# A change to a kernel

A Trainium2 kernel in Tile. Each change is traced through the code before it is run; then its result is given, and at the end why.

## The inputs

From the reference program:

~~~python
D_MODEL = 1024
BATCH = 1
SEQ = 256
DEPTH = 2
ATT_HEADS = 8
ATT_HEAD_DIM = 64
ATT_WIDTH = ATT_HEADS * ATT_HEAD_DIM
POOL_GROUPS = 4
POOL_GROUP_DIM = 64
POOL_WIDTH = POOL_GROUPS * POOL_GROUP_DIM
POOL_WINDOWS = (2, 4, 8, 16)
HGRN_HEADS = 4
HGRN_KEY_DIM = 64
HGRN_VAL_DIM = 64
HGRN_WIDTH = HGRN_HEADS * HGRN_KEY_DIM
MIX_WIDTH = ATT_WIDTH + POOL_WIDTH + HGRN_HEADS * HGRN_VAL_DIM
DILATED_GROUPS = ((128, 1), (512, 4), (2048, 16))
NUM_BUCKETS = 32
MAX_DISTANCE = 1024
HGRN_CHUNK = 64
D_FF = 2816
IN_SPLITS = (ATT_WIDTH, ATT_WIDTH, ATT_WIDTH, POOL_WIDTH,
             HGRN_WIDTH, HGRN_HEADS * HGRN_VAL_DIM, HGRN_WIDTH, HGRN_WIDTH,
             HGRN_HEADS * HGRN_VAL_DIM)
IN_COLS = sum(IN_SPLITS)
EPS = 1e-6
NEG = -1e30
kernel_name = "hybrid_dilated_pool_hgrn2_encoder"
_drawn_inputs = setup_inputs
def setup_inputs(seed: int = 0) -> dict:
    key = jax.random.key(seed)
    ks = jax.random.split(key, 20)
    nrm = lambda k, shape, sc: jax.random.normal(k, shape, jnp.float32) * sc
    return {
        "x": nrm(ks[0], (BATCH, SEQ, D_MODEL), 1.0),
        "ffn1_norm": 1.0 + nrm(ks[1], (DEPTH, D_MODEL), 0.1),
        "ffn1_w_gate": nrm(ks[2], (DEPTH, D_MODEL, D_FF), D_MODEL ** -0.5),
        "ffn1_w_up": nrm(ks[3], (DEPTH, D_MODEL, D_FF), D_MODEL ** -0.5),
        "ffn1_w_down": nrm(ks[4], (DEPTH, D_FF, D_MODEL), D_FF ** -0.5),
        "mix_norm": 1.0 + nrm(ks[5], (DEPTH, D_MODEL), 0.1),
        "w_in": nrm(ks[6], (DEPTH, D_MODEL, IN_COLS), D_MODEL ** -0.5),
        "q_norm": 1.0 + nrm(ks[7], (DEPTH, ATT_HEADS, ATT_HEAD_DIM), 0.1),
        "k_norm": 1.0 + nrm(ks[8], (DEPTH, ATT_HEADS, ATT_HEAD_DIM), 0.1),
        "rel_bias": nrm(ks[9], (NUM_BUCKETS, ATT_HEADS), 0.5),
        "pool_w": nrm(ks[10], (DEPTH, POOL_GROUPS, POOL_GROUP_DIM, POOL_GROUP_DIM), POOL_GROUP_DIM ** -0.5),
        "pool_scale": 1.0 + nrm(ks[11], (DEPTH, POOL_WIDTH), 0.1),
        "hgrn_lb_logits": nrm(ks[12], (2, DEPTH, HGRN_WIDTH), 1.0),
        "hgrn_norm": 1.0 + nrm(ks[13], (DEPTH, HGRN_VAL_DIM), 0.1),
        "w_out": nrm(ks[14], (DEPTH, MIX_WIDTH, D_MODEL), MIX_WIDTH ** -0.5),
        "ffn2_norm": 1.0 + nrm(ks[15], (DEPTH, D_MODEL), 0.1),
        "ffn2_w_gate": nrm(ks[16], (DEPTH, D_MODEL, D_FF), D_MODEL ** -0.5),
        "ffn2_w_up": nrm(ks[17], (DEPTH, D_MODEL, D_FF), D_MODEL ** -0.5),
        "ffn2_w_down": nrm(ks[18], (DEPTH, D_FF, D_MODEL), D_FF ** -0.5),
    }
def setup_inputs(seed=0):
    import zlib
    import numpy as np
    out = dict(_drawn_inputs(seed))
    spreads = {}
    factors = {'q_norm': 4.349, 'k_norm': 4.621}
    for name, (base, spread) in spreads.items():
        noise = np.random.default_rng([zlib.crc32(name.encode()), seed]).standard_normal(out[name].shape)
        drawn = base * np.exp(spread * noise) if base else spread * noise
        out[name] = __import__('jax').numpy.asarray(drawn.astype(out[name].dtype))
    for name, factor in factors.items():
        out[name] = (out[name] * factor).astype(out[name].dtype)
    return out
~~~

## The kernel

This version passes the check below.

~~~python
from contextlib import ExitStack
import numpy as np
import concourse.bass as bass
import concourse.tile as tile
from concourse import mybir
F32 = mybir.dt.float32
F32R = mybir.dt.float32r
U8 = mybir.dt.uint8
AF = mybir.ActivationFunctionType
ALU = mybir.AluOpType
PSUM = bass.MemoryType.PSUM
DRAM = bass.MemoryType.DRAM
P = 128
D = 1024
T = 256
KC = D // P
DFF = 2816
NB = DFF // 256
DEPTH = 2
EPS = 1e-6
NEG = -1e30
LEVELS = (1, 2, 4, 8, 16, 32, 64)
C_GAIN = 0
C_QG = 48
C_KG = 56
C_PS = 64
C_HN = 68
C_LB = 70
C_PW = 78
N_PRM = C_PW + 512
K_ID = 0
K_BO = 128
K_NSEL = 256
K_EPS = 257
K_ONE = 258
K_CNT = 260
N_CST = K_CNT + 512
HALF = 1024
IN_NAMES = ("hq", "zp", "q0", "q1", "k0", "k1", "hi", "v0", "v1", "hg")
TOKEN_MAJOR = ("hi", "v0", "v1")
LOOK = 4
FFN_HALVES = 6 * NB
IN_HALVES = 24
OUT_HALVES = 8
N_HALVES = DEPTH * (2 * FFN_HALVES + IN_HALVES + OUT_HALVES)
class Trunk:
    def __init__(self, ctx, tc, x_in, wall, prm_in, rel_in, cst_in, cst2_in, msk_in, y_out):
        self.tc, self.nc = tc, tc.nc
        self.wall, self.y_out = wall, y_out
        nc = self.nc
        pool = lambda name, bufs=1, **k: ctx.enter_context(tc.tile_pool(name=name, bufs=bufs, **k))
        self.cp = pool("const")
        self.stg = pool("stage", 4)
        self.whl = pool("whl", LOOK + 1)
        self.xp = pool("xp")
        self.wk = pool("wk", 2)
        self.mx = pool("mx")
        self.pg = pool("pg", 4, space=PSUM)
        self.py = pool("py", 4, space=PSUM)
        self.dr = pool("dr", space=DRAM)
        self.stage_t, self.split_t = {}, {}
        self.n_dma = 0
        self.n_split = 0
        self.cur = 0
        self.x = self.cp.tile([P, KC, T], F32, name="x")
        self.prm = self.cp.tile([P, N_PRM], F32, name="prm")
        self.cst = self.cp.tile([P, N_CST], F32, name="cst")
        self.msk = self.cp.tile([P, len(LEVELS), P], U8, name="msk")
        self.ones = self.cp.tile([P, P], F32, name="ones")
        self.bias = self.cp.tile([P, 2, 8, T], F32, name="bias")
        self.reset = self.cp.tile([P, 16, 64], F32, name="reset")
        self.lbc = self.cp.tile([P, 3, 4], F32, name="lbc")
        self.qgs = self.cp.tile([P, 8], F32, name="qgs")
        xr = x_in.rearrange("p (k t) -> p k t", k=KC)
        for j in range(4):
            nc.sync.dma_start(self.x[:, 2 * j:2 * j + 2, :], xr[:, 2 * j:2 * j + 2, :])
        nc.scalar.dma_start(self.prm, prm_in)
        nc.scalar.dma_start(self.cst, cst_in)
        self.feed_dma(0)
        self.ident = self.cst[:, K_ID:K_ID + P]
        self.bones = self.cst[:, K_BO:K_BO + P]
        self.eps = self.cst[:, K_EPS:K_EPS + 1]
        self.one = self.cst[:, K_ONE:K_ONE + 1]
        nc.vector.memset(self.ones, 1.0)
        self.rel_in, self.cst2_in, self.msk_in = rel_in, cst2_in, msk_in
    def feed_dma(self, upto):
        nc = self.nc
        while self.n_dma <= min(upto, N_HALVES - 1):
            t = self.stg.tile([P, HALF], F32, tag="stage", name="stage")
            nc.sync.dma_start(t, self.wall[self.n_dma])
            self.stage_t[self.n_dma] = t
            self.n_dma += 1
    def feed_split(self, upto):
        nc = self.nc
        while self.n_split <= min(upto, N_HALVES - 1):
            i = self.n_split
            self.feed_dma(i)
            st = self.stage_t.pop(i)
            hi = self.whl.tile([P, HALF], F32R, tag="hi", name="whi")
            lo = self.whl.tile([P, HALF], F32R, tag="lo", name="wlo")
            nc.scalar.activation(hi, st, AF.Copy)
            nc.vector.tensor_tensor(lo, st, hi.bitcast(F32), op=ALU.subtract)
            self.split_t[i] = (hi, lo)
            self.n_split += 1
    def ahead(self, i):
        self.feed_dma(i + LOOK + 4)
        self.feed_split(i + LOOK)
    def mm3(self, out, wh, wl, ah, al, start, stop):
        nc = self.nc
        nc.tensor.matmul(out, lhsT=wh, rhs=ah, start=start, stop=False, skip_group_check=True)
        nc.tensor.matmul(out, lhsT=wh, rhs=al, start=False, stop=False, skip_group_check=True)
        nc.tensor.matmul(out, lhsT=wl, rhs=ah, start=False, stop=stop, skip_group_check=True)
    def half(self, i, n):
        hi, lo = self.split_t[i]
        v = lambda t: t.rearrange("p (k c) -> p k c", k=n)
        return v(hi), v(lo)
    def proj_pair(self, i0, accs, mid=None):
        self.ahead(i0)
        ws = [self.half(i0 + n, KC) for n in range(4)]
        order = [(kc, n) for kc in range(4) for n in range(4)] + [(kc, n) for n in range(4) for kc in range(4, KC)]
        for kc, n in order:
            if (kc, n) == (KC - 1, 1) and mid is not None:
                mid()
            wh, wl = ws[n]
            self.mm3(accs[n // 2][:, n % 2, :], wh[:, kc, :], wl[:, kc, :], self.xh[:, kc, :], self.xl[:, kc, :],
                     start=(kc == 0 and n % 2 == 0), stop=(kc == KC - 1 and n % 2 == 1))
    def proj_half(self, i, acc, c):
        self.ahead(i)
        wh, wl = self.half(i, KC)
        for kc in range(KC):
            self.mm3(acc[:, c, :], wh[:, kc, :], wl[:, kc, :], self.xh[:, kc, :], self.xl[:, kc, :],
                     start=(kc == 0 and c == 0), stop=(kc == KC - 1 and c == 1))
    def tok_half(self, i, acc, c):
        self.ahead(i)
        wh, wl = self.half(i, 4)
        for tt in range(2):
            for kk in range(4):
                k = 4 * c + kk
                self.mm3(acc[:, tt, :], self.xh[:, k, tt * P:tt * P + P], self.xl[:, k, tt * P:tt * P + P],
                         wh[:, kk, :], wl[:, kk, :], start=(k == 0 and tt == 0), stop=(k == KC - 1 and tt == 1))
    def down(self, i, ys, ah, al, first, last, post=None):
        for c in range(KC):
            if c % 4 == 0:
                self.ahead(i + c // 4)
                wh, wl = self.half(i + c // 4, 2)
            s = slice(c % 4 * P, c % 4 * P + P)
            for f in range(2):
                self.mm3(ys[c // 2][:, c % 2, :], wh[:, f, s], wl[:, f, s], ah[:, f, :], al[:, f, :],
                         start=(first and c % 2 == 0 and f == 0), stop=(last and f == 1 and c % 2 == 1))
            if post is not None and c % 2 == 1:
                post(c // 2)
    def t2(self, name, dt=F32):
        return self.wk.tile([P, 2, T], dt, tag="t2", name=name, bufs=8)
    def new_xt(self):
        self.xh = self.xp.tile([P, KC, T], F32R, tag="xh", name="xh", bufs=2)
        self.xl = self.xp.tile([P, KC, T], F32R, tag="xl", name="xl", bufs=2)
        self.sf = self.wk.tile([P, T], F32, tag="sf", name="sf", bufs=1)
    def norm_pair(self, stage, j):
        nc = self.nc
        for k in (2 * j, 2 * j + 1):
            g = self.prm[:, C_GAIN + stage * 8 + k:C_GAIN + stage * 8 + k + 1]
            nc.scalar.activation(self.xh[:, k, :], self.x[:, k, :], AF.Copy, scale=g)
            nc.vector.scalar_tensor_tensor(self.xl[:, k, :], self.x[:, k, :], g, self.xh[:, k, :].bitcast(F32),
                                           op0=ALU.mult, op1=ALU.subtract)
        sq = self.t2("sq")
        nc.scalar.activation(sq, self.x[:, 2 * j:2 * j + 2, :], AF.Square)
        if j == 3 and stage % 3 != 2:
            self.tables = self.tc.keep_in_program_order(
                nc.scalar.preload_act_table_set("natural_log_exp_and_others"))
        if j == 0:
            nc.gpsimd.tensor_tensor(self.sf, sq[:, 0, :], sq[:, 1, :], op=ALU.add)
        else:
            nc.gpsimd.tensor_tensor(sq[:, 0, :], sq[:, 0, :], sq[:, 1, :], op=ALU.add)
            nc.gpsimd.tensor_tensor(self.sf, self.sf, sq[:, 0, :], op=ALU.add)
    def rms(self, cols=False):
        nc = self.nc
        n = 2 * T if cols else T
        ps = self.pg.tile([P, 512], F32, tag="g", name="ssq")
        nc.tensor.matmul(ps[:, 0:T], lhsT=self.ones, rhs=self.sf, start=True, stop=not cols, skip_group_check=True)
        if cols:
            for tt in range(2):
                nc.tensor.matmul(ps[:, T + tt * P:T + tt * P + P], lhsT=self.sf[:, tt * P:tt * P + P], rhs=self.ones,
                                 start=False, stop=(tt == 1), skip_group_check=True)
        r = self.wk.tile([P, 512], F32, tag="r", name="r", bufs=1)
        with self.tc.issue_after(self.tables.ins):
            nc.scalar.activation(r[:, 0:n], ps[:, 0:n], AF.Ln, scale=1.0 / D, bias=self.eps)
        nc.scalar.activation(r[:, 0:n], r[:, 0:n], AF.Exp, scale=-0.5)
        self.r = r
    def rb(self):
        return self.r[:, None, 0:T].to_broadcast([P, 2, T])
    def ffn(self, stage, post):
        nc = self.nc
        i0 = self.cur
        seq = []
        for b in range(NB):
            seq += [("g", b), ("u", b)]
            if b:
                seq.append(("d", b - 1))
        seq.append(("d", NB - 1))
        idx = {s: i0 + 2 * n for n, s in enumerate(seq)}
        hs = {}
        ys = None
        for b in range(NB):
            if b == 4 and stage == 0:
                self.setup()
            ga = self.pg.tile([P, 2, T], F32, tag="g", name="ga")
            ua = self.pg.tile([P, 2, T], F32, tag="g", name="ua")
            if b == 0:
                self.proj_pair(idx["g", 0], (ga, ua), mid=self.rms)
            else:
                for c in range(2):
                    self.proj_half(idx["g", b] + c, ga, c)
                for c in range(2):
                    self.proj_half(idx["u", b] + c, ua, c)
            g2 = self.t2("g2")
            u2 = self.t2("u2")
            hh = self.t2("hh", F32R)
            hl = self.t2("hl", F32R)
            nc.vector.tensor_tensor(g2, ga, self.rb(), op=ALU.mult)
            nc.scalar.activation(g2, g2, AF.Silu)
            nc.vector.tensor_tensor(u2, ua, self.rb(), op=ALU.mult)
            nc.vector.tensor_tensor(u2, u2, g2, op=ALU.mult)
            nc.scalar.activation(hh, u2, AF.Copy)
            nc.vector.tensor_tensor(hl, u2, hh.bitcast(F32), op=ALU.subtract)
            hs[b] = (hh, hl)
            if b == 0:
                ys = [self.py.tile([P, 2, T], F32, tag="y", name="ya") for _ in range(4)]
            else:
                self.down(idx["d", b - 1], ys, *hs[b - 1], first=(b == 1), last=False)
        nxt = self.xt_hook(stage)
        def fin(j):
            nc.vector.scalar_tensor_tensor(self.x[:, 2 * j:2 * j + 2, :],
                                           ys[j], 0.5,
                                           self.x[:, 2 * j:2 * j + 2, :], op0=ALU.mult, op1=ALU.add)
            post(j)
        nxt()
        self.down(idx["d", NB - 1], ys, *hs[NB - 1], first=False, last=True, post=fin)
        self.cur = i0 + FFN_HALVES
    def xt_hook(self, stage):
        return self.new_xt if stage < 5 else (lambda: None)
    def out_pair(self, j):
        nc = self.nc
        yr = self.y_out.rearrange("p (k t) -> p k t", k=KC)
        nc.sync.dma_start(yr[:, 2 * j:2 * j + 2, :], self.x[:, 2 * j:2 * j + 2, :])
    def setup(self):
        nc = self.nc
        cst2 = self.mx.tile([32, 1024], F32, tag="dw", name="cst2", bufs=2)
        rel = self.mx.tile([32, 8], F32, tag="rel", name="rel")
        nc.gpsimd.dma_start(cst2, self.cst2_in)
        nc.gpsimd.dma_start(rel, self.rel_in)
        mskf = self.mx.tile([P, len(LEVELS), P], F32, tag="Kp", name="mskf", bufs=2)
        nc.gpsimd.dma_start(mskf, self.msk_in.rearrange("p (l c) -> p l c", c=P))
        nc.vector.tensor_copy(self.msk, mskf)
        ps = self.pg.tile([P, 512], F32, tag="g", name="bps")
        nc.tensor.matmul(ps[0:8, :], lhsT=rel, rhs=cst2[:, 0:512], start=True, stop=True)
        brow = self.mx.tile([8, 512], F32, tag="dw", name="brow", bufs=2)
        nc.vector.tensor_tensor(brow, ps[0:8, :], cst2[0:8, 512:1024], op=ALU.add)
        dr = self.dr.tile([8, 512], F32, name="drow")
        nc.gpsimd.dma_start(dr, brow)
        skew = self.dr.tile([P, 8, 512], F32, name="skew")
        a, b = dr[:, :], skew[:, :, :]
        nc.gpsimd.dma_start(skew, bass.AP(tensor=a.tensor, offset=a.offset, ap=[[0, P], [512, 8], [1, 512]]))
        for qt in range(2):
            src = bass.AP(tensor=b.tensor, offset=b.offset + 255 - 128 * qt, ap=[[8 * 512 - 1, P], [512, 8], [1, 256]])
            nc.gpsimd.dma_start(self.bias[:, qt], src)
        nc.vector.memset(self.reset, 1.0)
        nc.vector.memset(self.reset[:, :, 0:1], 0.0)
        nc.vector.tensor_scalar(self.qgs, self.prm[:, C_QG:C_QG + 8], 0.125, None, op0=ALU.mult)
    def lower_bounds(self):
        nc = self.nc
        l0 = self.prm[:, C_LB:C_LB + 4]
        l1 = self.prm[:, C_LB + 4:C_LB + 8]
        tl = lambda n: self.mx.tile([P, 4], F32, tag="lb" + n, name="lb" + n)
        m, e0, e1, s, lb, z = (tl(n) for n in ("m", "e0", "e1", "s", "lb", "z"))
        nc.vector.tensor_tensor(m, l0, l1, op=ALU.max)
        nc.vector.tensor_tensor(e0, l0, m, op=ALU.subtract)
        nc.vector.tensor_tensor(e1, l1, m, op=ALU.subtract)
        with self.tc.issue_after(self.tables.ins):
            nc.scalar.activation(e0, e0, AF.Exp)
            nc.scalar.activation(e1, e1, AF.Exp)
        nc.vector.tensor_tensor(s, e0, e1, op=ALU.add)
        nc.vector.reciprocal(s, s)
        nc.vector.tensor_tensor(e0, e0, s, op=ALU.mult)
        nc.vector.tensor_tensor(e1, e1, s, op=ALU.mult)
        nc.vector.tensor_tensor(lb, e0, e1, op=ALU.add)
        nc.vector.tensor_tensor(lb, lb, e0, op=ALU.subtract)
        nc.vector.tensor_scalar(e1, lb, -1.0, 1.0, op0=ALU.mult, op1=ALU.add)
        for n, v in ((0, lb), (1, e1)):
            nc.vector.tensor_scalar(z, v, 0.0, NEG, op0=ALU.is_le, op1=ALU.mult)
            nc.vector.tensor_scalar(v, v, 2.0 ** -40, None, op0=ALU.max)
            nc.scalar.activation(v, v, AF.Ln)
            nc.vector.tensor_tensor(self.lbc[:, n, :], v, z, op=ALU.add)
        nc.vector.tensor_tensor(self.lbc[:, 2, :], self.lbc[:, 1, :], self.lbc[:, 0, :], op=ALU.subtract)
    def mixer(self, l):
        nc = self.nc
        mx, pg, py = self.mx, self.pg, self.py
        i0 = self.cur
        o0 = i0 + IN_HALVES
        V = {}
        def tl(tag, shape, dt=F32, **k):
            return mx.tile(shape, dt, tag=tag, name=tag, **k)
        def bank(name):
            return pg.tile([P, 2, T], F32, tag="g", name=name)
        def gates_evac(ga, gb):
            fl = V["fl"] = tl("dw", [P, 4, T], bufs=2)
            nc.vector.tensor_tensor(fl[:, 0:2, :], ga, self.rb(), op=ALU.mult)
            nc.vector.tensor_tensor(fl[:, 2:4, :], gb, self.rb(), op=ALU.mult)
        def gates_a():
            fl = V["fl"]
            ta = V["ta"] = tl("dw", [P, 4, T], bufs=2)
            nc.scalar.activation(ta, fl, AF.Abs)
            nc.scalar.activation(ta, ta, AF.Exp, scale=-1.0)
            nc.scalar.activation(ta, ta, AF.Ln, bias=self.one)
            nc.vector.scalar_tensor_tensor(ta, fl, 0.0, ta, op0=ALU.min, op1=ALU.subtract)
        def gates_b():
            fl, ls = V["fl"], V["ta"]
            k = V["k"] = tl("k", [P, 4, T])
            nc.vector.tensor_tensor(k, ls, fl, op=ALU.subtract)
            if l == 0:
                nc.scalar.activation(k, k, AF.Exp)
                V["gl"] = ls
            else:
                tb = tl("Qp", [P, 4, T], bufs=2)
                for h in range(4):
                    nc.scalar.activation(k[:, h, :], k[:, h, :], AF.Exp, bias=self.lbc[:, 1, h:h + 1])
                    nc.scalar.activation(tb[:, h, :], ls[:, h, :], AF.Abs, bias=self.lbc[:, 2, h:h + 1])
                nc.scalar.activation(tb, tb, AF.Exp, scale=-1.0)
                nc.scalar.activation(tb, tb, AF.Ln, bias=self.one)
                for h in range(4):
                    nc.vector.tensor_scalar(ls[:, h, :], ls[:, h, :], self.lbc[:, 1, h:h + 1], self.lbc[:, 0, h:h + 1],
                                            op0=ALU.add, op1=ALU.max)
                nc.vector.tensor_tensor(ls, ls, tb, op=ALU.add)
                V["gl"] = ls
        def scan():
            S = V["S"] = tl("S", [P, 16, 64])
            Y = V["Y"] = tl("Y", [P, 16, 64])
            fl = lambda t: t.rearrange("p a b -> p (a b)")
            nc.vector.tensor_tensor_scan(fl(S), fl(self.reset), fl(V["gl"]), initial=0.0, op0=ALU.mult, op1=ALU.add)
            nc.vector.scalar_tensor_tensor(fl(Y), fl(V["gl"]), self.cst[:, K_NSEL:K_NSEL + 1], fl(S),
                                           op0=ALU.mult, op1=ALU.add)
            tot = S[:, :, 63].rearrange("p (h s) -> p h s", s=4)
            for nm in ("o64", "o128"):
                V[nm] = tl(nm, [P, 4, 4])
                nc.vector.memset(V[nm], 0.0)
            nc.vector.tensor_scalar(V["o64"][:, :, 0::2], tot[:, :, 0::2], -1.0, None, op0=ALU.mult)
            nc.vector.tensor_scalar(V["o128"][:, :, 1], tot[:, :, 1], -1.0, None, op0=ALU.mult)
            nc.vector.scalar_tensor_tensor(V["o128"][:, :, 0], tot[:, :, 0], -1.0, tot[:, :, 1],
                                           op0=ALU.mult, op1=ALU.subtract)
            nc.vector.tensor_copy(V["o128"][:, :, 3], tot[:, :, 2])
        def hq_evac(acc):
            q = V["q"] = tl("q", [P, 4, T])
            r = self.r[0:64, None, 0:T].to_broadcast([64, 2, T])
            r2 = self.r[64:128, None, 0:T].to_broadcast([64, 2, T])
            nc.vector.tensor_tensor(q[0:64, 0:4:2, :], acc[0:64], r, op=ALU.mult)
            nc.vector.tensor_tensor(q[64:128, 1:4:2, :], acc[64:128], r2, op=ALU.mult)
            nc.scalar.activation(q[64:128, 0:4:2, :], q[0:64, 0:4:2, :], AF.Copy)
            nc.scalar.activation(q[0:64, 1:4:2, :], q[64:128, 1:4:2, :], AF.Copy)
        def lev_w(m):
            S, Y = V["S"], V["Y"]
            W = V["W", m] = tl("dw", [P, 4, T], bufs=2)
            wf = W.rearrange("p h t -> p (h t)")
            if m >= 64:
                off = V["o64" if m == 64 else "o128"].rearrange("p h s -> p (h s)")
                nc.vector.tensor_tensor(wf.rearrange("p (a b) -> p a b", b=64), Y,
                                        off[:, :, None].to_broadcast([P, 16, 64]), op=ALU.add)
            else:
                v = lambda t: t.rearrange("p a b -> p (a b)").rearrange("p (n c) -> p n c", c=2 * m)
                nc.vector.tensor_tensor(wf.rearrange("p (n c) -> p n c", c=2 * m), v(Y),
                                        v(S)[:, :, m - 1:m].to_broadcast([P, 512 // m, 2 * m]), op=ALU.subtract)
            w2 = wf.rearrange("p (n c) -> p n c", c=2 * m)
            nc.scalar.activation(w2[:, :, 0:m], w2[:, :, 0:m], AF.Exp, scale=-1.0)
            nc.scalar.activation(w2[:, :, m:2 * m], w2[:, :, m:2 * m], AF.Exp)
        def lev_qk(m):
            q, k, W = V["q"], V["k"], V["W", m]
            v = lambda t: t.rearrange("p h t -> p (h t)").rearrange("p (n c) -> p n c", c=2 * m)
            if m == 128:
                R = V["R"] = tl("Qp", [P, 4, T], bufs=2)
                nc.gpsimd.tensor_tensor(v(R)[0:64, :, m:], v(q)[0:64, :, m:], v(W)[0:64, :, m:], op=ALU.mult)
                nc.gpsimd.tensor_tensor(v(R)[64:128, :, :m], v(q)[64:128, :, :m], v(W)[64:128, :, :m], op=ALU.mult)
                nc.vector.tensor_tensor(v(R)[0:64, :, :m], v(k)[0:64, :, :m], v(W)[0:64, :, :m], op=ALU.mult)
                nc.vector.tensor_tensor(v(R)[64:128, :, m:], v(k)[64:128, :, m:], v(W)[64:128, :, m:], op=ALU.mult)
                return
            Q = V["Q", m] = tl("Qp", [P, 4, T], bufs=2)
            K = V["K", m] = tl("Kp", [P, 4, T], bufs=2)
            nc.gpsimd.memset(v(K)[0:64, :, m:], 0.0)
            nc.gpsimd.memset(v(K)[64:128, :, :m], 0.0)
            nc.gpsimd.tensor_tensor(Q, q, W, op=ALU.mult)
            nc.vector.tensor_tensor(v(K)[0:64, :, :m], v(k)[0:64, :, :m], v(W)[0:64, :, :m], op=ALU.mult)
            nc.vector.tensor_tensor(v(K)[64:128, :, m:], v(k)[64:128, :, m:], v(W)[64:128, :, m:], op=ALU.mult)
        def lev_mm(m):
            ps = V["ps", m] = [py.tile([P, 4, P], F32, tag="y", name="lev") for _ in range(2)]
            for hb in range(8):
                h, b = divmod(hb, 2)
                s = slice(b * P, b * P + P)
                o = slice((1 - b) * P, (1 - b) * P + P)
                if m == 128:
                    p = slice(0, 64) if b == 0 else slice(64, 128)
                    a, c = V["R"][p, h, s], V["R"][p, h, o]
                elif m == 0:
                    a, c = V["k"][:, h, s], V["q"][:, h, s]
                else:
                    a, c = V["K", m][:, h, s], V["Q", m][:, h, s]
                n = b * 4 + h if m == 128 else hb
                nc.tensor.matmul(ps[n // 4][:, n % 4, :], lhsT=a, rhs=c, start=(n % 4 == 0), stop=(n % 4 == 3),
                                 skip_group_check=True)
        def lev_put(m):
            for n, ps in enumerate(V["ps", m]):
                s = slice(4 * n, 4 * n + 4)
                if m == 0:
                    if n == 0:
                        V["Ad"] = tl("Ad", [P, 8, P])
                    nc.scalar.activation(V["Ad"][:, s], ps, AF.Copy)
                elif m == 128:
                    if n == 0:
                        V["Ao"] = tl("Kp", [P, 8, P], bufs=2)
                    nc.scalar.activation(V["Ao"][:, s], ps, AF.Copy)
                else:
                    mk = self.msk[:, LEVELS.index(m), None, :].to_broadcast([P, 4, P])
                    nc.vector.copy_predicated(V["Ad"][:, s], mk, ps)
        def rec_mm():
            ops = V["ops"] = bank("ops")
            vh = V["vh"]
            for hp in range(2):
                for e in range(2):
                    h = 2 * hp + e
                    for tb in range(2):
                        for n, sb in enumerate((tb, 1 - tb)):
                            A = V["Ad"][:, 2 * h + tb, :] if sb == tb else V["Ao"][:, 4 * sb + h, :]
                            nc.tensor.matmul(ops[e * 64:e * 64 + 64, hp, tb * P:tb * P + P],
                                             lhsT=vh[:, sb, h * 64:h * 64 + 64], rhs=A,
                                             start=(hp == 0 and tb == 0 and n == 0),
                                             stop=(hp == 1 and tb == 1 and n == 1), skip_group_check=True)
        def head_rs(sq, tag):
            ps = pg.tile([P, 512], F32, tag="g", name="hss")
            nc.tensor.matmul(ps, lhsT=self.bones, rhs=sq.rearrange("p a t -> p (a t)"), start=True, stop=True)
            rs = self.t2(tag)
            rf = rs.rearrange("p a t -> p (a t)")
            nc.scalar.activation(rf, ps, AF.Ln, scale=1.0 / 64, bias=self.eps)
            nc.scalar.activation(rf, rf, AF.Exp, scale=-0.5)
            return rs
        def rec_norm():
            ops = V["ops"]
            sq = self.t2("sq")
            nc.scalar.activation(sq, ops, AF.Square)
            rs = head_rs(sq, "rrs")
            nc.vector.tensor_tensor(rs, rs, ops, op=ALU.mult)
            nc.vector.scalar_tensor_tensor(rs, rs, self.prm[:, C_HN + l:C_HN + l + 1], V["hg"],
                                           op0=ALU.mult, op1=ALU.mult)
            nc.scalar.activation(self.yh[:, 2:4, :], rs, AF.Copy)
            nc.vector.tensor_tensor(self.yl[:, 2:4, :], rs, self.yh[:, 2:4, :].bitcast(F32), op=ALU.subtract)
        def hg_evac(acc):
            hg = V["hg"] = tl("hg", [P, 2, T])
            t = self.t2("hgt")
            nc.vector.tensor_tensor(hg, acc, self.rb(), op=ALU.mult)
            nc.scalar.activation(t, hg, AF.Abs)
            nc.scalar.activation(t, t, AF.Exp, scale=-1.0)
            nc.scalar.activation(t, t, AF.Ln, bias=self.one)
            nc.vector.scalar_tensor_tensor(t, hg, 0.0, t, op0=ALU.min, op1=ALU.subtract)
            nc.scalar.activation(t, t, AF.Exp)
            nc.vector.tensor_tensor(hg, hg, t, op=ALU.mult)
        def qk_evac(which, j, acc):
            if "z" + which not in V:
                V["z" + which] = tl("z" + which, [P, 4, T])
            z = V["z" + which]
            nc.vector.tensor_tensor(z[:, 2 * j:2 * j + 2, :], acc, self.rb(), op=ALU.mult)
            sq = V["sq" + which, j] = self.t2("sq")
            nc.scalar.activation(sq, z[:, 2 * j:2 * j + 2, :], AF.Square)
        def qk_norm(which, j):
            z = V["z" + which]
            rs = head_rs(V["sq" + which, j], "qrs")
            for n in range(2):
                t = 2 * j + n
                g = self.qgs[:, 4 * l + t:4 * l + t + 1] if which == "q" else self.prm[:, C_KG + 4 * l + t:C_KG + 4 * l + t + 1]
                nc.vector.scalar_tensor_tensor(z[:, t, :], z[:, t, :], g, rs[:, n, :], op0=ALU.mult, op1=ALU.mult)
        def tok_evac(dst, col, acc):
            for tt in range(2):
                nc.scalar.activation(dst[:, tt, col:col + T], acc[:, tt, :], AF.Copy,
                                     scale=self.r[:, T + tt * P:T + tt * P + 1])
        def att_scores(h):
            j, e = divmod(h, 2)
            p = slice(e * 64, e * 64 + 64)
            sc = bank("sc")
            for qt in range(2):
                nc.tensor.matmul(sc[:, qt, :], lhsT=V["zq"][p, j, qt * P:qt * P + P], rhs=V["zk"][p, j, :],
                                 start=(qt == 0), stop=(qt == 1), skip_group_check=True)
            pt = V["P", h] = self.t2("P")
            st = V["st", h] = tl("st", [P, 8], bufs=3)
            for qt in range(2):
                nc.vector.tensor_tensor_reduce(pt[:, qt, :], sc[:, qt, :], self.bias[:, qt, h, :], scale=1.0,
                                               scalar=-3.0e38, op0=ALU.add, op1=ALU.max, accum_out=st[:, qt:qt + 1])
            nc.vector.tensor_scalar(st[:, 2:4], st[:, 0:2], -1.0, None, op0=ALU.mult)
            for qt in range(2):
                nc.scalar.activation(pt[:, qt, :], pt[:, qt, :], AF.Exp, bias=st[:, 2 + qt:3 + qt],
                                     accum_out=st[:, 4 + qt:5 + qt])
            nc.vector.reciprocal(st[:, 6:8], st[:, 4:6])
            for qt in range(2):
                nc.vector.tensor_scalar(pt[:, qt, :], pt[:, qt, :], st[:, 6 + qt:7 + qt], None, op0=ALU.mult)
        def att_tr(h):
            pt = V["P", h]
            tp = bank("tp")
            for kt in range(2):
                for qt in range(2):
                    nc.tensor.transpose(tp[:, kt, qt * P:qt * P + P], pt[:, qt, kt * P:kt * P + P], self.ident)
            pT = V["PT", h] = self.t2("PT")
            nc.scalar.activation(pT, tp, AF.Copy)
        def att_pv(hp):
            va = V["va"]
            if hp % 2 == 0:
                V["pv"] = bank("pv")
            pv = V["pv"]
            for kt in range(2):
                for e in range(2):
                    h = 2 * hp + e
                    nc.tensor.matmul(pv[e * 64:e * 64 + 64, hp % 2, :], lhsT=va[:, kt, h * 64:h * 64 + 64],
                                     rhs=V["PT", h][:, kt, :], start=(kt == 0 and hp % 2 == 0),
                                     stop=(kt == 1 and hp % 2 == 1), skip_group_check=True)
            if hp % 2 == 1:
                s = slice(4 + hp - 1, 4 + hp + 1)
                nc.scalar.activation(self.yh[:, s, :], pv, AF.Copy)
                nc.vector.tensor_tensor(self.yl[:, s, :], pv, self.yh[:, s, :].bitcast(F32), op=ALU.subtract)
        def zp_evac(acc):
            u = V["u"] = tl("u", [P, 2, T + 32])
            nc.gpsimd.memset(u[:, :, 0:16], 0.0)
            nc.gpsimd.memset(u[:, :, T + 16:T + 32], 0.0)
            nc.vector.tensor_tensor(u[:, :, 16:16 + T], acc, self.rb(), op=ALU.mult)
        def pool_sums():
            u = V["u"]
            s2 = tl("Kp", [P, 2, T + 32], bufs=2)
            s4 = tl("Kp", [P, 2, T + 32], bufs=2)
            s8 = tl("Qp", [P, T + 32], bufs=2)
            add = lambda o, a, b: nc.gpsimd.tensor_tensor(o, a, b, op=ALU.add)
            add(s2[:, :, 1:T + 32], u[:, :, 0:T + 31], u[:, :, 1:T + 32])
            add(s4[:, :, 2:T + 30], s2[:, :, 1:T + 29], s2[:, :, 3:T + 31])
            add(s8[:, 4:T + 28], s4[:, 1, 2:T + 26], s4[:, 1, 6:T + 30])
            add(s4[64:128, 1, 16:16 + T], s8[64:128, 12:12 + T], s8[64:128, 20:20 + T])
            nc.gpsimd.tensor_copy(s4[0:64, 1, 16:16 + T], s8[0:64, 16:16 + T])
            nc.gpsimd.tensor_copy(s4[0:64, 0, 16:16 + T], s2[0:64, 0, 16:16 + T])
            cnt = self.cst[:, K_CNT:K_CNT + 512].rearrange("p (a t) -> p a t", a=2)
            pm = V["pm"] = tl("pm", [P, 2, T])
            nc.gpsimd.tensor_tensor(pm, s4[:, :, 16:16 + T], cnt, op=ALU.mult)
            nc.gpsimd.tensor_tensor(pm, pm, u[:, :, 16:16 + T], op=ALU.subtract)
        def pool_out():
            ps = bank("pps")
            for n in range(2):
                c = C_PW + (2 * l + n) * P
                nc.tensor.matmul(ps[:, n, :], lhsT=self.prm[:, c:c + P], rhs=V["pm"][:, n, :], start=(n == 0),
                                 stop=(n == 1), skip_group_check=True)
            for n in range(2):
                sc = self.prm[:, C_PS + 2 * l + n:C_PS + 2 * l + n + 1]
                nc.scalar.activation(self.yh[:, n, :], ps[:, n, :], AF.Copy, scale=sc)
                nc.vector.scalar_tensor_tensor(self.yl[:, n, :], ps[:, n, :], sc, self.yh[:, n, :].bitcast(F32),
                                               op0=ALU.mult, op1=ALU.subtract)
        ga, gb = bank("ga"), bank("gb")
        self.proj_pair(i0, (ga, gb), mid=lambda: self.rms(cols=True))
        gates_evac(ga, gb)
        if l == 0:
            self.lower_bounds()
        V["va"] = tl("va", [P, 2, 512])
        V["vh"] = tl("vh", [P, 2, T])
        ev = {
            "hq": hq_evac, "zp": zp_evac, "hg": hg_evac,
            "q0": lambda a: qk_evac("q", 0, a), "q1": lambda a: qk_evac("q", 1, a),
            "k0": lambda a: qk_evac("k", 0, a), "k1": lambda a: qk_evac("k", 1, a),
            "hi": lambda a: tok_evac(V["vh"], 0, a),
            "v0": lambda a: tok_evac(V["va"], 0, a), "v1": lambda a: tok_evac(V["va"], T, a),
        }
        plan = self.plan(dict(
            ga=gates_a, gb=gates_b, scan=scan, w=lev_w, qk=lev_qk, mm=lev_mm, put=lev_put, sums=pool_sums,
            qn=lambda w, j: qk_norm(w, j), sc=att_scores, tr=att_tr, pv=att_pv))
        for n, nm in enumerate(IN_NAMES):
            acc = bank(nm)
            for c in range(2):
                one = self.tok_half if nm in TOKEN_MAJOR else self.proj_half
                one(i0 + 4 + 2 * n + c, acc, c)
                if c == 1:
                    ev[nm](acc)
                for f in plan.get(2 * n + c, ()):
                    f()
        self.yh = self.xp.tile([P, KC, T], F32R, tag="xh", name="yh", bufs=2)
        self.yl = self.xp.tile([P, KC, T], F32R, tag="xl", name="yl", bufs=2)
        pool_out()
        for f in plan.get("tail", ()):
            f()
        ys = [py.tile([P, 2, T], F32, tag="y", name="wo") for _ in range(4)]
        rec_mm()
        self.down(o0, ys, self.yh[:, 0:2], self.yl[:, 0:2], first=True, last=False)
        rec_norm()
        self.down(o0 + 2, ys, self.yh[:, 4:6], self.yl[:, 4:6], first=False, last=False)
        self.down(o0 + 4, ys, self.yh[:, 6:8], self.yl[:, 6:8], first=False, last=False)
        yh, yl = self.yh, self.yl
        self.new_xt2 = None
        def fin(j):
            nc.vector.scalar_tensor_tensor(self.x[:, 2 * j:2 * j + 2, :],
                                           ys[j], 1.0,
                                           self.x[:, 2 * j:2 * j + 2, :], op0=ALU.mult, op1=ALU.add)
            self.norm_pair(3 * l + 2, j)
        self.new_xt()
        self.down(o0 + 6, ys, yh[:, 2:4], yl[:, 2:4], first=False, last=True, post=fin)
        self.cur = o0 + OUT_HALVES
    def plan(self, f):
        def lev(m):
            def g():
                f["w"](m)
                f["qk"](m)
            return g
        c = lambda k, *a: (lambda: f[k](*a))
        return {
            1: [c("ga")],
            2: [c("gb")],
            3: [c("scan"), c("sums")],
            4: [lev(1)],
            5: [c("mm", 0), c("put", 0)],
            6: [lev(2), c("qn", "q", 0)],
            7: [c("mm", 1), c("put", 1)],
            8: [lev(4), c("qn", "q", 1)],
            9: [c("mm", 2), c("put", 2)],
            10: [lev(8), c("qn", "k", 0)],
            11: [c("mm", 4), c("put", 4)],
            12: [lev(16), c("qn", "k", 1)],
            13: [c("mm", 8), c("put", 8)],
            14: [lev(32), c("sc", 0)],
            15: [c("mm", 16), c("put", 16), c("sc", 1)],
            16: [lev(64), c("tr", 0), c("sc", 2)],
            17: [c("mm", 32), c("put", 32), c("tr", 1), c("sc", 3)],
            18: [lev(128), c("pv", 0) if False else c("tr", 2)] if False else [lev(128)],
            19: [c("mm", 64), c("put", 64)],
            "tail": [c("mm", 128), c("put", 128)] + [c("pv", 0), c("tr", 2), c("sc", 4), c("tr", 3), c("sc", 5),
                     c("pv", 1), c("tr", 4), c("sc", 6), c("tr", 5), c("sc", 7), c("pv", 2), c("tr", 6), c("tr", 7),
                     c("pv", 3)],
        }
    def body(self):
        nc = self.nc
        self.new_xt()
        for j in range(4):
            self.norm_pair(0, j)
        for l in range(DEPTH):
            self.ffn(3 * l, lambda j, l=l: self.norm_pair(3 * l + 1, j))
            self.mixer(l)
            if l + 1 < DEPTH:
                self.ffn(3 * l + 2, lambda j, l=l: self.norm_pair(3 * l + 3, j))
            else:
                self.ffn(3 * l + 2, self.out_pair)
def trunk_kernel(tc, *aps):
    with ExitStack() as ctx:
        ctx.enter_context(tc.manual_schedule(engines={mybir.EngineType.SP}))
        Trunk(ctx, tc, *aps).body()
def _cols(w):
    n = w.shape[1] // P
    return w.reshape(KC, P, n, P).transpose(2, 1, 0, 3).reshape(n, P, HALF)
def _toks(w):
    n = w.shape[1] // 256
    return w.reshape(2, 4, P, n, 256).transpose(3, 0, 2, 1, 4).reshape(2 * n, P, HALF)
def _rows(w):
    n = w.shape[0] // 256
    return w.reshape(n, 2, P, 2, 512).transpose(0, 3, 2, 1, 4).reshape(2 * n, P, HALF)
def _in_order():
    a = np.arange
    part = lambda o: a(o, o + 256)
    ff, fb = part(2304), part(2560)
    gates = np.concatenate([np.concatenate([ff[64 * h:64 * h + 64], fb[64 * h:64 * h + 64]]) for h in range(4)])
    cols = dict(q0=part(0), q1=part(256), k0=part(512), k1=part(768), v0=part(1024), v1=part(1280), zp=part(1536),
                hq=part(1792), hi=part(2048), hg=part(2816))
    return [("gates", gates)] + [(n, cols[n]) for n in IN_NAMES]
def _out_order():
    a = np.arange
    return np.concatenate([a(512, 768), a(0, 512), a(768, 1024)])
def _pack(inp):
    wall = np.empty((N_HALVES, P, HALF), np.float32)
    n = 0
    def put(a):
        nonlocal n
        wall[n:n + len(a)] = a
        n += len(a)
    for l in range(DEPTH):
        for part in ("ffn1", "mix", "ffn2"):
            if part == "mix":
                for nm, cols in _in_order():
                    put((_toks if nm in TOKEN_MAJOR else _cols)(inp["w_in"][l][:, cols]))
                put(_rows(inp["w_out"][l][_out_order()]))
                continue
            g, u = _cols(inp[part + "_w_gate"][l]), _cols(inp[part + "_w_up"][l])
            d = _rows(inp[part + "_w_down"][l])
            for b in range(NB):
                put(g[2 * b:2 * b + 2])
                put(u[2 * b:2 * b + 2])
                if b:
                    put(d[2 * b - 2:2 * b])
            put(d[2 * NB - 2:])
    prm = np.zeros((P, N_PRM), np.float32)
    for l in range(DEPTH):
        for s, nm in enumerate(("ffn1_norm", "mix_norm", "ffn2_norm")):
            c = C_GAIN + (3 * l + s) * 8
            prm[:, c:c + 8] = inp[nm][l].reshape(8, P).T
        prm[:, C_QG + 4 * l:C_QG + 4 * l + 4] = inp["q_norm"][l].reshape(4, P).T
        prm[:, C_KG + 4 * l:C_KG + 4 * l + 4] = inp["k_norm"][l].reshape(4, P).T
        prm[:, C_PS + 2 * l:C_PS + 2 * l + 2] = inp["pool_scale"][l].reshape(2, P).T
        prm[0:64, C_HN + l] = inp["hgrn_norm"][l]
        prm[64:128, C_HN + l] = inp["hgrn_norm"][l]
        for h in range(4):
            prm[0:64, C_LB + 4 * l + h] = inp["hgrn_lb_logits"][0, l, 64 * h:64 * h + 64]
            prm[64:128, C_LB + 4 * l + h] = inp["hgrn_lb_logits"][1, l, 64 * h:64 * h + 64]
        for n_ in range(2):
            c = C_PW + (2 * l + n_) * P
            prm[0:64, c:c + 64] = inp["pool_w"][l, 2 * n_]
            prm[64:128, c + 64:c + 128] = inp["pool_w"][l, 2 * n_ + 1]
    x = np.ascontiguousarray(inp["x"][0].T.reshape(KC, P, T).transpose(1, 0, 2).reshape(P, KC * T))
    return x, wall, prm
def _constants():
    cst = np.zeros((P, N_CST), np.float32)
    cst[:, K_ID:K_ID + P] = np.eye(P)
    cst[0:64, K_BO:K_BO + 64] = 1.0
    cst[64:128, K_BO + 64:K_BO + 128] = 1.0
    cst[64:128, K_NSEL] = -1.0
    cst[:, K_EPS] = EPS
    cst[:, K_ONE] = 1.0
    t = np.arange(T)
    for g, win in enumerate((2, 4, 8, 16)):
        n = np.clip(t + win - win // 2, 0, T) - np.clip(t - win // 2, 0, T)
        j, e = divmod(g, 2)
        cst[e * 64:e * 64 + 64, K_CNT + j * T:K_CNT + (j + 1) * T] = np.float32(1.0) / n.astype(np.float32)
    rel = np.arange(511) - 255
    n = np.abs(rel)
    large = 8 + (np.log(np.maximum(n, 1) / 8.0) / np.log(128.0) * 8).astype(np.int64)
    buck = np.where(rel > 0, 16, 0) + np.where(n < 8, n, np.minimum(large, 15))
    cnt = (n <= 64).astype(int) + (rel % 4 == 0) + (rel % 16 == 0)
    cst2 = np.zeros((32, 1024), np.float32)
    cst2[buck, np.arange(511)] = 1.0
    cst2[:8, 512:1023] = np.where(cnt > 0, np.log(np.maximum(cnt, 1)), NEG)
    s, t = np.arange(P)[:, None], np.arange(P)[None, :]
    msk = np.stack([((s // (2 * m) == t // (2 * m)) & (s // m != t // m)) for m in LEVELS], 1)
    return cst, cst2, msk.astype(np.float32).reshape(P, len(LEVELS) * P)
def kernel(**inputs):
    import concourse.bacc as bacc
    from concourse.bass_utils import run_bass_kernel_spmd
    inp = {k: np.asarray(v) for k, v in inputs.items()}
    x, wall, prm = _pack(inp)
    cst, cst2, msk = _constants()
    arrays = dict(x_t=x, w_all=wall, params=prm, rel=np.ascontiguousarray(inp["rel_bias"]), cst=cst, cst2=cst2, msk=msk)
    nc = bacc.Bacc("TRN2", target_bir_lowering=False, num_devices=1)
    args = [nc.dram_tensor(n, a.shape, mybir.dt.from_np(a.dtype), kind="ExternalInput").ap() for n, a in arrays.items()]
    args.append(nc.dram_tensor("y_t", (P, KC * T), F32, kind="ExternalOutput").ap())
    with tile.TileContext(nc) as tc:
        trunk_kernel(tc, *args)
    r = run_bass_kernel_spmd(nc, [arrays], core_ids=[0])
    y = r.results[0]["y_t"].reshape(P, KC, T).transpose(2, 1, 0).reshape(1, T, D)
    return np.ascontiguousarray(y)
~~~

## The check

Each version is built for the chip and then run in the instruction-level simulator with its race detector on. The run must end, and the outputs must be finite and agree with the reference within bounds. A version can fail by a data race, a semaphore race, a deadlock, NaN or inf, wrong values, a read of memory that it has not written, or a refusal by the build. The simulator fills memory that was never written with NaN and refuses most reads of bytes that still belong to an earlier tile. Tile gives a tile its slot at its first write; tiles of one tag take their slots in the order in which the code first writes them, while other ready work may be reordered; a deadlock over slots is found when the kernel is built.

## Change 1, to the kernel above

~~~diff
--- before.py
+++ after.py
@@ -72,22 +72,25 @@
         self.lbc = self.cp.tile([P, 3, 4], F32, name="lbc")
         self.qgs = self.cp.tile([P, 8], F32, name="qgs")
         xr = x_in.rearrange("p (k t) -> p k t", k=KC)
+        nc.scalar.dma_start(self.prm[:, 0:C_PW], prm_in[:, 0:C_PW])
+        self.feed_dma(0, pieces=2)
         for j in range(4):
             nc.sync.dma_start(self.x[:, 2 * j:2 * j + 2, :], xr[:, 2 * j:2 * j + 2, :])
-        nc.scalar.dma_start(self.prm, prm_in)
-        nc.scalar.dma_start(self.cst, cst_in)
-        self.feed_dma(0)
+        self.feed_dma(2)
+        self.prm_in, self.cst_in = prm_in, cst_in
         self.ident = self.cst[:, K_ID:K_ID + P]
         self.bones = self.cst[:, K_BO:K_BO + P]
         self.eps = self.cst[:, K_EPS:K_EPS + 1]
         self.one = self.cst[:, K_ONE:K_ONE + 1]
         nc.vector.memset(self.ones, 1.0)
         self.rel_in, self.cst2_in, self.msk_in = rel_in, cst2_in, msk_in
-    def feed_dma(self, upto):
+    def feed_dma(self, upto, pieces=1):
         nc = self.nc
         while self.n_dma <= min(upto, N_HALVES - 1):
             t = self.stg.tile([P, HALF], F32, tag="stage", name="stage")
-            nc.sync.dma_start(t, self.wall[self.n_dma])
+            w = HALF // pieces
+            for q in range(pieces):
+                nc.sync.dma_start(t[:, q * w:q * w + w], self.wall[self.n_dma][:, q * w:q * w + w])
             self.stage_t[self.n_dma] = t
             self.n_dma += 1
     def feed_split(self, upto):
@@ -98,8 +101,10 @@
             st = self.stage_t.pop(i)
             hi = self.whl.tile([P, HALF], F32R, tag="hi", name="whi")
             lo = self.whl.tile([P, HALF], F32R, tag="lo", name="wlo")
-            nc.scalar.activation(hi, st, AF.Copy)
-            nc.vector.tensor_tensor(lo, st, hi.bitcast(F32), op=ALU.subtract)
+            w = HALF if i else HALF // 2
+            for q in range(0, HALF, w):
+                nc.scalar.activation(hi[:, q:q + w], st[:, q:q + w], AF.Copy)
+                nc.vector.tensor_tensor(lo[:, q:q + w], st[:, q:q + w], hi[:, q:q + w].bitcast(F32), op=ALU.subtract)
             self.split_t[i] = (hi, lo)
             self.n_split += 1
     def ahead(self, i):
@@ -205,12 +210,14 @@
                 self.setup()
             ga = self.pg.tile([P, 2, T], F32, tag="g", name="ga")
             ua = self.pg.tile([P, 2, T], F32, tag="g", name="ua")
-            if b == 0:
+            if b == 0 and stage > 0:
                 self.proj_pair(idx["g", 0], (ga, ua), mid=self.rms)
             else:
                 for c in range(2):
                     self.proj_half(idx["g", b] + c, ga, c)
                 for c in range(2):
+                    if b == 0 and c == 1:
+                        self.rms()
                     self.proj_half(idx["u", b] + c, ua, c)
             g2 = self.t2("g2")
             u2 = self.t2("u2")
@@ -244,6 +251,8 @@
         nc.sync.dma_start(yr[:, 2 * j:2 * j + 2, :], self.x[:, 2 * j:2 * j + 2, :])
     def setup(self):
         nc = self.nc
+        nc.gpsimd.dma_start(self.cst, self.cst_in)
+        nc.gpsimd.dma_start(self.prm[:, C_PW:], self.prm_in[:, C_PW:])
         cst2 = self.mx.tile([32, 1024], F32, tag="dw", name="cst2", bufs=2)
         rel = self.mx.tile([32, 8], F32, tag="rel", name="rel")
         nc.gpsimd.dma_start(cst2, self.cst2_in)
@@ -631,6 +640,7 @@
     def body(self):
         nc = self.nc
         self.new_xt()
+        self.feed_split(0)
         for j in range(4):
             self.norm_pair(0, j)
         for l in range(DEPTH):
~~~

### Trace

1. The diff, hunk by hunk.
 - `__init__`: `prm` is loaded only in columns `0:C_PW` (0 to 77) on the ACT queue. Half 0 goes out in two pieces on SP ahead of `x`, and `feed_dma(2)` follows. The loads of `cst` and of the rest of `prm` are gone, and their sources are kept as `self.prm_in, self.cst_in`.
 - `feed_dma`: new `pieces` argument, cutting a `[P, 1024]` stage tile into column pieces.
 - `feed_split`: half 0 is split in two 512-column steps on ACT and DVE, into tags `hi` and `lo`.
 - `ffn`: stage 0, b = 0 uses `proj_half` in place of `proj_pair`, with `self.rms()` before the last half.
 - `setup`: gains the DMA of `cst` and of `prm[:, C_PW:]`, on the GpSimd queue.
 - `body`: `self.feed_split(0)` before the first `norm_pair`.

2. DMA pieces. With `pieces=2`, `w` = 512, so q = 0 covers columns 0:512 and q = 1 covers 512:1024. Together they fill the 1024 columns of one stage tile. `self.wall[0]` is `[128, 1024]`, sliced the same way, so both sides are `[128, 512]` F32. `feed_dma(2)` then adds halves 1 and 2 in one piece each. Three stage tiles are live in a pool of 4 slots, so nothing waits there.

3. Split pieces. For i = 0, `w` = 512 and `range(0, 1024, 512)` gives q = 0 and 512. For i > 0, `w` = 1024 gives one pass. Each `lo` piece reads the `hi` piece written one line above, in the same columns. `hi.bitcast(F32)` before was of the whole tile, and now `hi[:, q:q + w].bitcast(F32)` is of a slice with the same 4-byte element, so shapes agree. Both pieces land in one tile before `self.split_t[0]` is used. This closes.

4. Do the stage and `whl` slots still turn over when halves are taken singly? After `feed_split(0)`, `n_split` = 1 and `n_dma` = 3. `proj_half(0, ...)` calls `ahead(0)`: `feed_dma(8)` traces halves 3 to 8, and `feed_split(4)` traces splits 1 to 4.
 - Half 3 takes the fourth stage slot. Half 4 waits for split 0, half 5 for split 1, and half 8 for split 4.
 - Splits 0 to 4 take the 5 `whl` slots without waiting for a matmul.
 - `ahead(1)` adds half 9 and split 5. Split 5 needs the slot of half 0, whose matmuls stand earlier in the code. Half 9 needs split 5.
 - A middle trip, `ahead(3)`, asks for half 11 and split 7. Split 7 waits for the matmuls of half 2, which precede those of half 3.

 No wait points to a later half, so no cycle. SP carries only these loads and the `x` loads at this point.

5. PSUM in the new b = 0 branch. `ga` is first written by half 0, `ua` by half 2, and `ssq` by `rms` before half 3. That is 3 of the 4 banks of tag `g`. In `proj_half`, `start=(kc == 0 and c == 0)` clears the bits of one bank once, and c = 1 writes columns whose bits are clear, so it overwrites them first. The PSUM page of the Trainium skill states that rule for a bank shared by groups with disjoint columns. `stop` falls on kc = 7, c = 1. The `rms` matmul between the halves of `ua` goes to another bank. This closes.

6. What does `rms` read in stage 0, and who wrote it?
 - `self.ones`: written by `nc.vector.memset(self.ones, 1.0)`.
 - `self.sf`: written by the four `norm_pair(0, j)` calls.
 - `self.tables`: set by `norm_pair(0, 3)`, since 0 % 3 is not 2.
 - `self.eps`: a view, `self.eps = self.cst[:, K_EPS:K_EPS + 1]`, that is column 257 of `cst`.

 The view copies nothing. Its bytes must come from a write to `cst`. The removed line `nc.scalar.dma_start(self.cst, cst_in)` was that write.

7. Where is `cst` written now? The only writer is `nc.gpsimd.dma_start(self.cst, self.cst_in)` in `setup`. Its only call is under `if b == 4 and stage == 0:`. The first trips of `ffn(0)` are:
 - b = 0: the condition is false; `ga` and `ua` are projected, and at c == 1 of the second loop `self.rms()` runs.
 - b = 1, 2, 3: no `setup`.
 - b = 4: `setup` runs, and `cst` is written for the first time.

 So `nc.scalar.activation(r[:, 0:n], ps[:, 0:n], AF.Ln, scale=1.0 / D, bias=self.eps)` is traced four trips before the first write of its bias operand.

8. Could the scheduler put the later DMA ahead of this read? Dependencies follow the order of the code. A read followed by a write is a write-after-read, so the DMA is held behind the `Ln`, not the `Ln` behind the DMA. Reordering cannot supply the value. Nor does another line touch column 257: `memset` goes to `ones`, and `prm` is a different tile. Since a tile also takes its slot at its first write, `cst` does not even have a slot when the read is reached.

9. Would the value matter if the read ran? The bias of an ACTIVATE is added before the function, as the ScalarE page of the Trainium skill says (`func(scale * in + bias)`). Unwritten bytes are NaN in the simulator. `Ln` and `Exp` would give NaN in all of `r`, and `nc.vector.tensor_tensor(g2, ga, self.rb(), op=ALU.mult)` would spread it into `g2`, `u2` and `self.x`. That is a consequence of the same read, which comes first.

10. The other readers of `cst`. `self.bones`, `self.ident`, `self.one`, `K_NSEL` and `K_CNT` are read from `lower_bounds` and the mixer onward (`gates_a`, `scan`, `pool_sums`, `head_rs`, `att_tr`). The mixer follows all of `ffn(0)`, hence `setup`. They are written in time. Only `eps` has a reader before b = 4.

11. The split of `prm`. Before b = 4, `norm_pair(0, j)` reads `C_GAIN` columns 0 to 7, inside `0:C_PW`. `setup` reads `C_QG` columns 48 to 55, `lower_bounds` reads 70 to 77, and the last of these is C_PW − 1. The columns from 78 are read only by `pool_out`, after `setup` wrote `self.prm[:, C_PW:]`. The two DMAs cover columns 0 to 77 and 78 to 589 without overlap. This closes.

12. New work in `body`. `feed_split(0)` runs after `new_xt` and needs only half 0, already sent. Its two ACT copies and two DVE subtracts stand ahead of the `norm_pair` instructions and share no tile with them.

13. Weighing. The staging, splits, slots, banks and the `prm` halves all hold. The one fault is on every schedule: the `Ln` of the first `rms` takes its bias from column 257 of `cst`, whose only write is traced at b = 4, and no ordering can place it earlier. Whether the build notices or the simulator meets the bytes, the fault is a read of never-written memory; NaN downstream is its effect. The forecast is a failure by that read.

Verdict before the run: it reads memory that it has not written, or goes out of bounds (chance of passing: 2 in 100).

### Result

The version read memory that it had not written, or went out of bounds.

~~~text
RuntimeError: Attempt to read data for sbuf tensor cst_85 (id: 8) accessed memory that's uninitialized
~~~

## Trying a fix

Step 7 found it: the message's `cst_85` is the tile `cst`, read through `self.eps` as the bias of the first `Ln`. A repair can write that column before `rms`; a `memset` of `EPS` does so and leaves the large load in `setup`.

~~~diff
--- before.py
+++ after.py
@@ -84,4 +84,5 @@
         self.one = self.cst[:, K_ONE:K_ONE + 1]
         nc.vector.memset(self.ones, 1.0)
+        nc.vector.memset(self.eps, EPS)
         self.rel_in, self.cst2_in, self.msk_in = rel_in, cst2_in, msk_in
     def feed_dma(self, upto, pieces=1):
~~~

Column 257 now holds 1e-6 before the first `Ln`, and no other `cst` column is read before `setup`. The DMA in `setup` rewrites the column with the same value; Tile holds it behind the `memset` and the `Ln`, and later readers behind it. No tile or space is added. What remains is a second fault hidden by the first, in the new load order or slots; steps 4, 5 and 11 make that unlikely. Chance of passing: 91 in 100.

The patched version passed the check.

The run confirms that column 257 was the missing write and that no second fault lay behind it; the patched version was not run on a chip. The `memset` cures the fault and keeps the whole change. It gives up one freedom: the `cst` DMA in `setup` must wait for the `memset` and the `Ln` of b = 0. A separate `[P, 1]` tile for `self.eps` would avoid that wait.

## Why change 1 failed

A bias read from a tile needs an earlier write in the order of the code; the rule comes from the check, which here fails a read of memory that the version has not written. Before the change, `nc.scalar.dma_start(self.cst, cst_in)` in `__init__` stood ahead of every reader and gave each view its bytes.

A chip would be harmed too (not run): the code would add whatever bytes lie there as the bias before `Ln`, since the Trainium skill's ScalarE page gives `func(scale * in + bias)`.

The trace in hindsight. The forecast was right. Step 7 decided it, and step 6 found the view that makes the moved DMA matter. Step 10's "Only `eps` has a reader before b = 4" holds when checked against the code: `one`, `bones`, `ident`, `K_NSEL` and `K_CNT` are used in the mixer, after `ffn(0)`. The patched version bears this out, since it writes only the `eps` column early and passes. The counts of steps 4 and 11 (halves up to 8 at `ahead(0)`, columns 0 to 77 and 78 to 589) recount correctly. One detail of step 10 is false: `lower_bounds` reads no column of `cst`, so those reads begin in the mixer; the verdict does not rest on it. The result agrees with step 8 that reordering could not supply the value.

To carry over. When a load is moved later, list every view of that tile, and find the first read through each, down to single columns such as a bias; each must come, in code order, after the new place of the load or after another write of the bytes that it reads, as the `memset` is here.
